# A change to a kernel

A Trainium2 kernel in raw Bass. Each change is traced through the code before it is run; then its result is given, and at the end why.

## The inputs

From the reference program:

~~~python
D_MODEL = 1024
BATCH = 1
SEQ = 256
DEPTH = 2
N_MIXERS = 2
N_META = 16
GRID_W = 64
NA_KH = 8
NA_KW = 16
NA_HEADS = 16
NA_HEAD_DIM = D_MODEL // NA_HEADS
DA_HEADS = 8
DA_HEAD_DIM = D_MODEL // (2 * DA_HEADS)
T5_BUCKETS = 32
T5_MAX_DIST = 128
Q_BLOCK = 128
D_FF = int(math.ceil(8 * D_MODEL / 3 / 128)) * 128
FFN_RES = 0.5
RMS_EPS = 1e-6
N_A_LAYERS = (DEPTH + 1) // 2
N_B_LAYERS = DEPTH // 2
DEPTH_2 = 1
CHUNK = 64
RW_HEADS = 8
RW_HEAD_DIM = 64
RW_WIDTH = RW_HEADS * RW_HEAD_DIM
RW_DECAY_LORA = 64
RW_AAA_LORA = 64
RW_GATE_LORA = 128
RW_GN_EPS = 64e-5
ML_HEADS = 4
ML_HEAD_DIM = 128
ML_WIDTH = ML_HEADS * ML_HEAD_DIM
ML_CONV = 4
ML_NORM_EPS = 1e-5
N_BRANCH = 2
PEER_HEADS = 8
PEER_KEYS = 128
PEER_EXPERTS = PEER_KEYS * PEER_KEYS
PEER_QDIM = 256
PEER_HALF = PEER_QDIM // 2
PEER_TOPK = 16
PEER_TOKEN_BLOCK = 128
RW_COLS = 3 * RW_WIDTH + RW_DECAY_LORA + RW_AAA_LORA + RW_GATE_LORA
ML_COLS = 4 * ML_WIDTH + 2 * ML_HEADS
GATE_COLS = N_BRANCH * D_MODEL
def setup_inputs(seed=0):
    out = dict(first_inputs(seed))
    for name, value in second_inputs(seed + 1).items():
        if name != "x":
            out[name + "_2"] = value
    return out
def setup_inputs(seed=0):
    import zlib
    import numpy as np
    out = dict(_drawn_inputs(seed))
    spreads = {}
    factors = {'da_subln_g': 4.03,
     'norm1_g_2': 6.213,
     'rw_a0_2': 6.694,
     'rw_k_k_2': 36.72,
     'rw_k_a_2': 5.085,
     'rw_gn_w_2': 64.0,
     'rw_gn_b_2': 64.0,
     'ml_conv_q_b_2': 200.0,
     'ml_conv_k_b_2': 200.0,
     'ml_b_i_2': 64.0,
     'ml_norm_w_2': 64.0,
     'gate_b_2': 8.0,
     'norm2_g_2': 50.24,
     'final_g_2': 21.571,
     'rw_w0_2': 4.647,
     'rw_w_up_2': 8.0,
     'ml_conv_q_w_2': 8.0,
     'ml_conv_k_w_2': 8.0,
     'ml_b_f_2': 21.501,
     'peer_w_q_2': 3.575,
     'peer_sub_keys_2': 3.46,
     'peer_u_2': 4.238,
     'peer_v_2': 3.545}
    for name, (base, spread) in spreads.items():
        noise = np.random.default_rng([zlib.crc32(name.encode()), seed]).standard_normal(out[name].shape)
        drawn = base * np.exp(spread * noise) if base else spread * noise
        out[name] = __import__('jax').numpy.asarray(drawn.astype(out[name].dtype))
    for name, factor in factors.items():
        out[name] = (out[name] * factor).astype(out[name].dtype)
    return out
~~~

## The kernel

This version passes the check below. Parts that the changes do not touch are left out, as marked.

~~~python
from contextlib import ExitStack
import numpy as np
import concourse.bass as bass
from concourse import mybir
F32 = mybir.dt.float32
F32R = mybir.dt.float32r
U32 = mybir.dt.uint32
ALU = mybir.AluOpType
ACT = mybir.ActivationFunctionType
AX = mybir.AxisListType
P = 128
D = 1024
KD = D // P
SEQ = 256
META = 16
T = SEQ + META
# ... lines 17 to 31 left out
MH = 4
# ... lines 33 to 35 left out
GN_EPS = 64e-5
LN_EPS = 1e-5
LEVELS = 6
# ... lines 39 to 44 stand in the diff
_at = 0
for _name, _n in [("norm_g", 12 * 8), ("norm1_g", 8), ("norm2_g", 8), ("b_qk", 16), ("b_o", 8), ("mu", 14),
                  ("w0", 4), ("a0", 4), ("k_k", 4), ("k_a", 4), ("r_k", 4), ("cq_w", 16), ("cq_b", 4),
# ... lines 48 to 50 left out
N_COLUMNS = _at
# ... lines 52 to 55 left out
class Tally:
    def __init__(self, sem):
        self.sem = sem
        self.base = 0
    def at(self, k):
        return k + self.base
    def advance(self, k):
        self.base += k
class Chain:
    def __init__(self, eng, tally):
        self.eng, self.tally = eng, tally
# ... lines 67 to 73 left out
        self.n, _, self.cols = ap.shape
        self.marks = marks
    def used(self, slot, turn):
        return turn * (SLOTS * self.marks // self.n) + -(-(slot + 1) * self.marks // self.n)
def plan_ring(stream):
    last, fills, first = [None] * SLOTS, [0] * SLOTS, 0
    for w in stream:
        w.first = first
# ... lines 82 to 87 left out
def back(slot, turn, n):
    return (slot - n, turn) if slot >= n else (slot - n + SLOTS, turn - 1)
# ... lines 90 to 106 left out
def early(index, k):
    return isinstance(index, int) and index < k
def program(nc, a, out, part="all", dump=None):
    dump = dump or {}
    with ExitStack() as whole:
        def sb_in(ctx, name, shape, dt=F32):
            return ctx.enter_context(nc.sbuf_tensor(name, shape, dt))
        def tally(name):
            return Tally(whole.enter_context(nc.semaphore(name)))
        ps = whole.enter_context(nc.psum_tensor("ps", [P, 8, 512], F32))
        ring = sb_in(whole, "ring", [P, SLOTS, SLOT_COLS])
        h = sb_in(whole, "h", [P, KD, T])
        cols = sb_in(whole, "cols", [P, N_COLUMNS])
        ident = sb_in(whole, "ident", [P, P])
# ... lines 121 to 123 left out
        ring_full = [tally(f"ring_full_{s}") for s in range(SLOTS)]
        loaded = tally("loaded")
        stored = tally("stored")
        v_step, a_step, p_step = tally("v_step"), tally("a_step"), tally("p_step")
        mm_done, evac = tally("mm_done"), tally("evac")
        silu_done = tally("silu_done")
# ... lines 130 to 136 stand in the diff
        order = []
        if part != "second":
            for i in range(DEPTH):
                kind = ("na", "da")[i % 2]
# ... lines 141 to 147 stand in the diff
            sp.dma_start(ring[:, slot, 0:w.cols], w.ap[index]).then_inc(ring_full[slot].sem, 16)
        def load_head(sp, w):
            for i in range(min(SLOTS, w.n)):
                if w.held[i] is not None:
                    sp.wait_ge(lo_done.sem, w.held[i] + 1)
                load_item(sp, w, i, i)
        def load_stage(sp, name):
            w = W[name]
            for i, slot, turn in grouped(sp, w.n, SLOTS):
                if early(i, SLOTS):
                    continue
                sp.wait_ge(lo_done.sem, i + (w.first - SLOTS + 1))
# ... lines 160 to 187 stand in the diff
        def linear(name, rhs, kt, ntok, nbuf, take):
            w = W[name]
            outputs = w.n * w.cols // P // kt
            marks = w.marks // outputs
            with ExitStack() as c:
                parts = [sb_in(c, f"{name}_{part}", [P, 2, w.cols], F32R) for part in ("hi", "lo")]
                with nc.Block() as block:
                    @block.sync
                    def _(sp):
                        load_stage(sp, name)
                    @block.scalar
                    def _(act):
                        for i, slot, turn in grouped(act, w.n, SLOTS):
                            take_hi(act, w, parts, i, slot, turn)
                    @block.tensor
                    def _(pe):
                        pe_linear(pe, w, parts, rhs, kt, ntok, nbuf)
                    @block.vector
                    def _(dve):
                        def take_outputs(slot, turn):
                            for m, within in outputs_of(w, kt, slot, turn):
                                dve.wait_ge(mm_done.sem, m * marks + (mm_done.base + marks))
# ... lines 210 to 281 left out
                def _(act):
                    for half in halves:
                        nc.scalar.activation(dst[0][:, half, 0:ntok], src[:, half, 0:ntok], ACT.Copy).then_inc(split_hi.sem, 1)
# ... lines 285 to 299 left out
                    def _(sp):
                        load_stage(sp, name)
                    @block.tensor
                    def _(pe):
                        pe_linear(pe, w, parts, x, KD, ntok, 4)
# ... lines 305 to 345 left out
                sp.dma_start(cols[:, :], a["cols"]).then_inc(loaded.sem, 16)
                sp.dma_start(ident[:, :], a["ident"]).then_inc(loaded.sem, 16)
# ... lines 348 to 356 left out
                def _(sp):
                    sp.dma_start(dump["h"], h[:, :, :]).then_inc(stored.sem, 16)
                    sp.wait_ge(stored.sem, stored.at(16))
# ... lines 360 to 363 left out
    whole, sb_in, tally, ps, h = (env[x] for x in ("whole", "sb_in", "tally", "ps", "h"))
    W, col, ident = (env[x] for x in ("W", "col", "ident"))
    loaded, v_step, mm_done, evac = (env[x] for x in ("loaded", "v_step", "mm_done", "evac"))
    renorm, gate_up, linear, load_stage = (env[x] for x in ("renorm", "gate_up", "linear", "load_stage"))
# ... lines 368 to 374 left out
        x_parts = [sb_in(ctx, f"x_{part}", [P, KD, T], F32R) for part in ("hi", "lo")]
        y = sb_in(ctx, "y", [P, KD, T])
        sq = sb_in(ctx, "sq", [P, KD, T])
        std = sb_in(ctx, "std", [P, T])
        rstd = sb_in(ctx, "rstd", [P, T])
        def row(name, parts, lo=0, hi=None):
# ... lines 381 to 407 left out
                    take = lambda m, bank: nc.vector.tensor_scalar(qk[:, m, :], ps[:, bank, 0:T], env["cols"][:, bass.ds(COLUMNS["b_qk"][0] + m, 1)], None, ALU.add)
# ... lines 409 to 416 left out
                        def _(sp):
                            load_stage(sp, f"{kind}_v")
# ... lines 419 to 422 left out
                                pe.wait_ge(env["lo_done"].sem, w.first + item + 1)
# ... lines 424 to 432 left out
                        def _(act):
                            for item in range(w.n):
                                env["take_hi"](act, w, parts, item, item % SLOTS, item // SLOTS)
# ... lines 436 to 465 left out
                        def _(act):
                            act.wait_ge(s["lam_in"].sem, s["lam_in"].at(1))
                            nc.scalar.activation(small[:, 4:6], small[:, 2:4], ACT.Exp).then_inc(s["lam_exp"].sem, 1)
# ... lines 469 to 631 left out
                    def _(dve):
                        for m in range(8):
                            dve.wait_ge(s["out_turned"].sem, s["out_turned"].at(m + 1))
                            nc.vector.tensor_copy(o_t[:, m, 0:ntok], ps[:, m, 0:ntok]).then_inc(s["out_copied"].sem, 1)
# ... lines 636 to 639 left out
                    take_o = lambda m, bank: nc.vector.tensor_scalar(y[:, m, 0:ntok], ps[:, bank, 0:ntok], env["cols"][:, bass.ds(COLUMNS["b_o"][0] + m, 1)], None, ALU.add)
# ... lines 641 to 645 left out
            def _(sp):
                sp.dma_start(rows[:, :], a["rows_a"]).then_inc(loaded.sem, 16)
                sp.wait_ge(loaded.sem, loaded.at(16))
# ... lines 649 to 664 left out
    sb_in, tally, ps, h, ring, W, col, ident, ones = (
        env[x] for x in ("sb_in", "tally", "ps", "h", "ring", "W", "col", "ident", "ones"))
    loaded, stored, v_step, a_step, mm_done, evac = (env[x] for x in ("loaded", "stored", "v_step", "a_step", "mm_done", "evac"))
    renorm, linear, split, dump = (env[x] for x in ("renorm", "linear", "split", "dump"))
    V, A = nc.vector, nc.scalar
# ... lines 670 to 673 left out
                def _(sp):
                    sp.dma_start(dump[name], src).then_inc(stored.sem, 16)
                    sp.wait_ge(stored.sem, stored.at(16))
# ... lines 677 to 705 left out
            linear("w_in", x_parts, KD, SEQ, 4, lambda m, bank: V.tensor_copy(z[:, m, :], ps[:, bank, 0:SEQ]))
# ... lines 707 to 722 left out
                def _(act):
                    for m in range(16):
                        A.activation(z[:, 30 + m, :], z[:, 30 + m, :], ACT.Sigmoid, bias=col("gate_b", m))
# ... lines 726 to 738 left out
                def _(dve):
                    link = Chain(dve, v_step)
                    V.tensor_copy(both[:, 0:4, :], y_rw[:, :, :])
                    link(V.tensor_copy(both[:, 4:8, :], y_ml[:, :, :]))
            split(both, y_parts, SEQ)
            linear("p_rw", [part[:, 0:4, :] for part in y_parts], 4, SEQ, 4, lambda m, bank: V.tensor_tensor(merged[:, m, :], ps[:, bank, 0:SEQ], z[:, 30 + m, :], ALU.mult))
            linear("p_ml", [part[:, 4:8, :] for part in y_parts], 4, SEQ, 4, lambda m, bank: V.tensor_tensor(merged_ml[:, m, :], ps[:, bank, 0:SEQ], z[:, 38 + m, :], ALU.mult))
            with nc.Block() as block:
                @block.vector
                def _(dve):
                    Chain(dve, v_step)(V.tensor_tensor(merged[:, :, :], merged[:, :, :], merged_ml[:, :, :], ALU.add))
            split(merged, m_parts, SEQ)
            linear("w_out", m_parts, KD, SEQ, 4, lambda m, bank: V.tensor_tensor(h[:, m, 0:SEQ], ps[:, bank, 0:SEQ], h[:, m, 0:SEQ], ALU.add))
# ... lines 752 to 754 left out
    sb_in, tally, ps, col, ident, v_step, a_step, loaded = (
        env[x] for x in ("sb_in", "tally", "ps", "col", "ident", "v_step", "a_step", "loaded"))
    V, A = nc.vector, nc.scalar
    AFTER, NOT_BEFORE, LEVEL, LEVEL_T, EYE = 0, 1, 2, 8, 9
    def flags(*names):
        return [tally("rw_" + n) for n in names]
# ... lines 761 to 834 left out
                    link(V.tensor_scalar(one_less[:, :], env["cols"][:, COLUMNS["k_a"][0]:COLUMNS["k_a"][0] + 4], -1.0, 1.0, ALU.mult, ALU.add))
# ... lines 836 to 838 left out
                def _(pe):
                    for m in range(4):
                        mm = nc.tensor.matmul(ps[:, m, 0:SEQ], head_ones[:, :], tmp[:, m, :], start=True, stop=True)
                    mm.then_inc(kk_sum.sem, 1)
                @block.scalar
                def _(act):
                    act.wait_ge(kk_sum.sem, 1)
                    A.activation(tmp[:, :, :], ps[:, 0:4, 0:SEQ], ACT.Sqrt).then_inc(kk_norm.sem, 1)
# ... lines 847 to 865 left out
                def _(act):
                    A.activation(prev[:, :, :], prev[:, :, :], ACT.Exp).then_inc(grown.sem, 1)
                    A.activation(tmp[:, :, :], level[:, :, :], ACT.Exp, scale=-1.0).then_inc(grown.sem, 1)
                    A.activation(log_decay[:, :, :], level[:, :, :], ACT.Exp).then_inc(grown.sem, 1)
# ... lines 870 to 1024 left out
                def _(act):
                    for ch in range(NCH):
                        act.wait_ge(y_ready.sem, ch + 1)
                        A.activation(y[:, ch, :], ps[:, 2 + ch % 2, 0:256], ACT.Copy).then_inc(y_copied.sem, 1)
# ... lines 1029 to 1056 left out
                def _(act):
                    act.wait_ge(rw_var.sem, 1)
                    A.activation(inv_std, inv_std, ACT.Sqrt).then_inc(rw_std.sem, 1)
# ... lines 1060 to 1089 left out
                def _(act):
                    for m in range(4):
                        act.wait_ge(back_turned.sem, m + 1)
                        A.activation(y_t[:, m, :], ps[:, m, 0:SEQ], ACT.Copy)
def turn_back(nc, env, name, y, y_t):
    ps, ident = env["ps"], env["ident"]
# ... lines 1096 to 1104 left out
        def _(act):
            for m in range(4):
                act.wait_ge(turned.sem, m + 1)
                nc.scalar.activation(y_t[:, m, :], ps[:, m, 0:SEQ], ACT.Copy)
def mlstm(nc, a, env, z, row, masks, gates_if, y_t):
    sb_in, tally, ps, col, ident, ones, v_step, loaded = (
        env[x] for x in ("sb_in", "tally", "ps", "col", "ident", "ones", "v_step", "loaded"))
    V, A = nc.vector, nc.scalar
# ... lines 1113 to 1115 left out
    def flags(*names):
        return [tally("ml_" + n) for n in names]
    with ExitStack() as c:
# ... lines 1119 to 1137 left out
            def _(sp):
                sp.dma_start(causal[:, :], a["causal"]).then_inc(loaded.sem, 16)
                sp.wait_ge(loaded.sem, loaded.at(16))
# ... lines 1141 to 1160 left out
            def _(act):
                act.wait_ge(conv.sem, 1)
                A.activation(k[:, :, :], k[:, :, :], ACT.Silu).then_inc(silu.sem, 1)
                A.activation(q[:, :, :], q[:, :, :], ACT.Silu)
# ... lines 1165 to 1237 left out
        qk_ready, exp_ready, scored, s_turned = flags("qk_ready", "exp_ready", "scored", "s_turned")
# ... lines 1239 to 1272 left out
        local, s_next, within, within_copied, across, mixed = flags("local", "s_next", "within", "within_copied", "across", "mixed")
        two = lambda bank, n: ps[0:n, bank:bank + 2, 0:2 * DV].rearrange("p b (h v) -> p b h v", h=2)
        with nc.Block() as block:
# ... lines 1276 to 1298 left out
            def _(act):
                for ch in range(NCH):
                    act.wait_ge(within.sem, ch + 1)
                    A.activation(mix[:, MH * ch:MH * ch + MH, :].rearrange("p (b h) v -> p b h v", b=2), two(4, CH), ACT.Copy).then_inc(within_copied.sem, 1)
            @block.vector
            def _(dve):
                link = Chain(dve, v_step)
                for ch in range(NCH - 1):
# ... lines 1307 to 1309 left out
                    for hd in range(MH):
                        n = MH * ch + hd
                        last = V.scalar_tensor_tensor(out=state[:, n + MH, :], in0=state[:, n, :], scalar=old[:, n:n + 1],
                                                      in1=ps[:, 2 * (ch % 2) + hd // 2, DV * (hd % 2):DV * (hd % 2) + DV], op0=ALU.mult, op1=ALU.add)
                    last.then_inc(s_next.sem, 1)
                for ch in range(NCH):
                    dve.wait_ge(within_copied.sem, ch + 1)
                    dve.wait_ge(across.sem, ch + 1)
                    for hd in range(MH):
                        n = MH * ch + hd
                        last = V.scalar_tensor_tensor(out=mix[:, n, :], in0=ps[0:CH, 6 + hd // 2, DV * (hd % 2):DV * (hd % 2) + DV],
# ... lines 1321 to 1324 left out
        sq = tok_k[:, :, :].rearrange("p c (h v) -> p (c h) v", h=MH)
        wide = lambda s: s[0:CH].unsqueeze(2).broadcast_to([CH, NG, P])
        with nc.Block() as block:
            @block.scalar
            def _(act):
                A.activation(den[0:CH], mix[:, :, P], ACT.Abs).then_inc(den_abs.sem, 1)
                act.wait_ge(ml_var.sem, 1)
                A.activation(tmp[0:CH], tmp[0:CH], ACT.Sqrt).then_inc(ml_std.sem, 1)
            @block.vector
            def _(dve):
# ... lines 1335 to 1347 left out
                link(V.tensor_tensor(by_head, by_head, wide(inv), ALU.mult))
                link(V.tensor_tensor(y[:, :, :], y[:, :, :], row("ml_w", CH).unsqueeze(1).broadcast_to([CH, NCH, ML]), ALU.mult))
                link(V.tensor_tensor(y[:, :, :], y[:, :, :], tok_o[:, :, :], ALU.mult))
# ... lines 1351 to 1358 stand in the diff
    def flags(*names):
# ... lines 1360 to 1395 stand in the diff
                    for tb in range(2):
                        for n in range(SETS):
# ... lines 1398 to 1418 stand in the diff
                            for n in range(SETS):
                                last = V.max(top[:, n, lo], src[n])
# ... lines 1421 to 1427 left out
                        for hd in range(PH):
                            last = V.tensor_tensor(cand[:, hd, :].rearrange("p (a b) -> p a b", a=TOPK),
                                                   top[:, 2 * hd, :].unsqueeze(2).broadcast_to([P, TOPK, TOPK]),
                                                   top[:, 2 * hd + 1, :].unsqueeze(1).broadcast_to([P, TOPK, TOPK]), ALU.add)
                        link(last)
# ... lines 1433 to 1475 stand in the diff
            def _(sp):
                sp.dma_start(iota[:, :], a["iota"]).then_inc(loaded.sem, 16)
                sp.wait_ge(loaded.sem, loaded.at(16))
# ... lines 1479 to 1535 stand in the diff
                    sp.dma_start(ring[:, 2 * r, 0:D], w.ap[j * 2]).then_inc(ring_full[2 * r].sem, 16)
                    sp.wait_ge(lo_v.sem, j - (PAIRS - 1))
# ... lines 1538 to 1554 stand in the diff
                    for k in range(KD):
                        for n, (left, right) in enumerate(TERMS):
                            mm = nc.tensor.matmul(ps[:, 4 + b, 0:SEQ], u_parts[left][:, P * k:P * k + P], x_parts[right][:, k, :],
# ... lines 1558 to 1565 stand in the diff
                    slot = 2 * r + (kind == "v")
                    act.wait_ge(ring_full[slot].sem, turn * 16 + 16 * (w.fills_before[slot] + 1))
                    parts, used, done = (u_parts, u_done, hi_u) if kind == "u" else (v_parts, v_done, hi_v)
                    if not early(j, 1):
                        act.wait_ge(used.sem, j)
                    A.activation(parts[0][:, :], ring[:, slot, 0:D], ACT.Copy).then_inc(done.sem, 1)
                def finish(j, b, r, turn):
                    act.wait_ge(u_done.sem, j + 1)
                    if not early(j, 2):
# ... lines 1575 to 1585 stand in the diff
                    parts, hi, lo = (u_parts, hi_u, lo_u) if kind == "u" else (v_parts, hi_v, lo_v)
                    dve.wait_ge(hi.sem, j + 1)
                    V.tensor_tensor(parts[1][:, :], ring[:, 2 * r + (kind == "v"), 0:D], parts[0][:, :].bitcast(F32),
# ... lines 1589 to 1595 stand in the diff
                        dve.wait_ge(v_done.sem, j - 1)
                    V.tensor_copy(active[0][:, b, :], product[:, b, :]).then_inc(active_hi_done.sem, 1)
                    dve.wait_ge(active_hi_done.sem, j + 1)
# ... lines 1599 to 1612 stand in the diff
            def _(pe):
                for n in range(4):
                    tb, hf = divmod(n, 2)
# ... lines 1616 to 1619 left out
            def _(act):
                for n in range(4):
                    tb, hf = divmod(n, 2)
# ... lines 1623 to 1626 left out
        with nc.Block() as block:
            @block.sync
            def _(sp):
                sp.dma_start(final_g, a["final_g"]).then_inc(loaded.sem, 16)
                for tb in range(2):
                    sp.wait_ge(finished.sem, tb + 1)
                    sp.dma_start(out[P * tb:P * tb + P, :], x_tok[:, tb, :]).then_inc(stored.sem, 16)
# ... lines 1634 to 1660 left out
    n, _, k, _ = t.shape
# ... lines 1662 to 1665 left out
    n, _, k, _ = t.shape
# ... lines 1667 to 1672 left out
    pos = np.concatenate([np.arange(META, T), np.arange(META)])
# ... lines 1674 to 1679 left out
    con = np.ascontiguousarray
# ... lines 1681 to 1694 left out
    at = np.arange(SEQ)
# ... lines 1696 to 1722 left out
def second_arrays(i, out):
    con = np.ascontiguousarray
# ... lines 1725 to 1728 left out
    out["p_rw"] = con(stream_items(i["p_rw_2"][0], 2))
    out["p_ml"] = con(stream_items(i["p_ml_2"][0], 2))
    out["w_out"] = con(stream_items(i["w_out_2"][0], 1))
# ... lines 1732 to 1738 stand in the diff
    gn = np.stack([i["rw_gn_w_2"][0], i["rw_gn_b_2"][0]]).reshape(2, 4, 2, CH).transpose(2, 0, 1, 3)
    out["gn_rows"] = con(np.repeat(gn, CH, 0).reshape(P, 2 * 256))
# ... lines 1741 to 1753 left out
    at = np.arange(P)
# ... lines 1755 to 1767 left out
~~~

## The check

Each version is built for the chip and then run in the instruction-level simulator with its race detector on. The run must end, and the outputs must be finite and agree with the reference within bounds. A version can fail by a data race, a semaphore race, a deadlock, NaN or inf, wrong values, a read of memory that it has not written, or a refusal by the build. The simulator fills memory that was never written with NaN and refuses most reads of bytes that still belong to an earlier tile.

## Change 1, to the kernel above

~~~diff
--- before.py
+++ after.py
@@ -39,6 +39,8 @@
 PH = 8
 TOPK = 16
 NKEY = 128
+EARLY = 46
+LATE = NKEY - EARLY
 SLOTS = 4
 SLOT_COLS = 11 * P
 COLUMNS = {}
@@ -130,7 +132,8 @@
         hi_done, lo_done, hidden_hi = tally("hi_done"), tally("lo_done"), tally("hidden_hi")
         squared, summed, var_ready, std_ready = (tally(x) for x in ("squared", "summed", "var_ready", "std_ready"))
         marks = {"na_qk": 16, "na_v": 8, "na_o": 8, "da_qk": 16, "da_v": 8, "da_o": 8, "w_in": Z_TILES,
-                 "p_rw": 8, "p_ml": 8, "w_out": 8, "peer_q": 16, "peer_uv": 2 * NKEY}
+                 "p_rw": 8, "p_ml": 8, "w_out": 8, "peer_q": 16, "peer_u_early": EARLY, "peer_v_early": EARLY,
+                 "peer_uv_late": 2 * LATE}
         for n in range(2 * DEPTH):
             marks[f"gate_up_{n}"], marks[f"down_{n}"] = 2 * KF, 2 * KD
         W = {name: Weights(a[name], n) for name, n in marks.items()}
@@ -141,7 +144,7 @@
                 order += [f"gate_up_{2 * i}", f"down_{2 * i}", f"{kind}_qk", f"{kind}_v", f"{kind}_o",
                           f"gate_up_{2 * i + 1}", f"down_{2 * i + 1}"]
         if part != "first":
-            order += ["w_in", "p_rw", "p_ml", "w_out", "peer_q", "peer_uv"]
+            order += ["w_in", "p_rw", "p_ml", "w_out", "peer_q", "peer_u_early", "peer_v_early", "peer_uv_late"]
         plan_ring([W[name] for name in order])
         follows = dict(zip(order, order[1:]))
         def load_item(sp, w, index, slot):
@@ -160,28 +163,28 @@
                 load_item(sp, w, i, slot)
             if name in follows:
                 load_head(sp, W[follows[name]])
-        def take_hi(act, w, parts, i, slot, turn):
+        def take_hi(act, w, parts, i, slot, turn, nparts=2):
             act.wait_ge(ring_full[slot].sem, turn * 16 + 16 * (w.fills_before[slot] + 1))
-            if not early(i, 2):
-                act.wait_ge(mm_done.sem, w.used(*back(slot, turn, 2)) + mm_done.base)
-            nc.scalar.activation(parts[0][:, slot % 2, 0:w.cols], ring[:, slot, 0:w.cols], ACT.Copy).then_inc(hi_done.sem, 1)
-        def take_lo(dve, w, parts, i, slot):
-            dve.wait_ge(hi_done.sem, i + (w.first + 1))
-            nc.vector.tensor_tensor(parts[1][:, slot % 2, 0:w.cols], ring[:, slot, 0:w.cols],
-                                    parts[0][:, slot % 2, 0:w.cols].bitcast(F32), ALU.subtract).then_inc(lo_done.sem, 1)
-        def pe_linear(pe, w, parts, rhs, kt, ntok, nbuf):
+            if not early(i, nparts):
+                act.wait_ge(mm_done.sem, w.used(*back(slot, turn, nparts)) + mm_done.base)
+            nc.scalar.activation(parts[0][:, slot % nparts, 0:w.cols], ring[:, slot, 0:w.cols], ACT.Copy).then_inc(hi_done.sem, 1)
+        def take_lo(eng, w, parts, i, slot, nparts=2):
+            eng.wait_ge(hi_done.sem, i + (w.first + 1))
+            eng.tensor_tensor(parts[1][:, slot % nparts, 0:w.cols], ring[:, slot, 0:w.cols],
+                              parts[0][:, slot % nparts, 0:w.cols].bitcast(F32), ALU.subtract).then_inc(lo_done.sem, 1)
+        def pe_linear(pe, w, parts, rhs, kt, ntok, nbuf, bank0=0, nparts=2):
             per_item = w.cols // P
             for i, slot, turn in grouped(pe, w.n, SLOTS):
                 pe.wait_ge(lo_done.sem, i + (w.first + 1))
                 for t in range(per_item):
                     within, k = divmod(slot * per_item + t, kt)
                     m = turn * (SLOTS * per_item // kt) + within
-                    bank = within % nbuf
+                    bank = bank0 + within % nbuf
                     if k == 0 and not early(m, nbuf):
                         pe.wait_ge(evac.sem, m + (evac.base - nbuf + 1))
                     cols = slice(t * P, (t + 1) * P)
                     for n, (left, right) in enumerate(((0, 0), (0, 1), (1, 0))):
-                        mm = nc.tensor.matmul(ps[:, bank, 0:ntok], parts[left][:, slot % 2, cols], rhs[right][:, k, 0:ntok],
+                        mm = nc.tensor.matmul(ps[:, bank, 0:ntok], parts[left][:, slot % nparts, cols], rhs[right][:, k, 0:ntok],
                                               start=(k == 0 and n == 0), stop=(k == kt - 1 and n == 2))
                     if k == kt - 1 or t == per_item - 1:
                         mm.then_inc(mm_done.sem, 1)
@@ -1351,8 +1354,10 @@
         turn_back(nc, env, "ml", y, y_t)
 def peer(nc, a, out, env, save):
     sb_in, tally, ps, h, ring, W, ident, ones = (env[x] for x in ("sb_in", "tally", "ps", "h", "ring", "W", "ident", "ones"))
-    loaded, stored, v_step, mm_done = (env[x] for x in ("loaded", "stored", "v_step", "mm_done"))
-    renorm, linear, ring_full = (env[x] for x in ("renorm", "linear", "ring_full"))
+    loaded, stored, v_step, mm_done, evac = (env[x] for x in ("loaded", "stored", "v_step", "mm_done", "evac"))
+    renorm, linear, ring_full, load_stage = (env[x] for x in ("renorm", "linear", "ring_full", "load_stage"))
+    lo_done = env["lo_done"]
+    take_hi, take_lo, pe_linear = (env[x] for x in ("take_hi", "take_lo", "pe_linear"))
     V, A = nc.vector, nc.scalar
     SETS = 2 * PH
     SEL = PH * TOPK
@@ -1360,36 +1365,41 @@
         return [tally("peer_" + n) for n in names]
     with ExitStack() as ctx:
         x_parts = [sb_in(ctx, f"tok_{part}", [P, KD, SEQ], F32R) for part in ("hi", "lo")]
+        G_early = sb_in(ctx, "gate_map_early", [P, SEQ, EARLY])
         with ExitStack() as c:
-            x = sb_in(c, "tok", [P, KD, SEQ])
             iota = sb_in(c, "iota_k", [P, TOPK])
-            sq = sb_in(c, "sq_p", [P, KD, SEQ])
-            std, rstd = sb_in(c, "std_p", [P, SEQ]), sb_in(c, "rstd_p", [P, SEQ])
             q = sb_in(c, "peer_qs", [P, SETS, SEQ])
             keys = sb_in(c, "sub_keys", [P, SETS, NKEY])
+            with nc.Block() as block:
+                @block.sync
+                def _(sp):
+                    sp.dma_start(keys[:, :, :], a["sub_keys"].rearrange("p (s k) -> p s k", s=SETS)).then_inc(loaded.sem, 16)
+                    sp.dma_start(iota[:, :], a["iota"][:, 0:TOPK]).then_inc(loaded.sem, 16)
+                    sp.wait_ge(loaded.sem, loaded.at(32))
+            loaded.advance(32)
+            with ExitStack() as normed:
+                x = sb_in(normed, "tok", [P, KD, SEQ])
+                sq = sb_in(normed, "sq_p", [P, KD, SEQ])
+                std, rstd = sb_in(normed, "std_p", [P, SEQ]), sb_in(normed, "rstd_p", [P, SEQ])
+                renorm(None, None, None, ("norm2_g", 0), x, x_parts, SEQ, sq, std, rstd)
+            linear("peer_q", x_parts, KD, SEQ, 4, lambda m, bank: V.tensor_copy(q[:, m, :], ps[:, bank, 0:SEQ]))
+            second_score = sb_in(c, "second_score", [P, SETS, NKEY])
             rest = sb_in(c, "rest", [P, SETS, NKEY])
             top = sb_in(c, "peer_top", [P, SETS, TOPK])
             idx = sb_in(c, "peer_idx", [P, SETS, TOPK], U32)
             idx_f = sb_in(c, "peer_idx_f", [P, SETS, TOPK])
             cand = sb_in(c, "cand", [P, PH, TOPK * TOPK])
             cand_rest = sb_in(c, "cand_rest", [P, PH, TOPK * TOPK])
-            best = sb_in(c, "best", [P, PH, TOPK])
+            hot = cand_rest[:, :, :].rearrange("p h (k a) -> p (h k) a", a=TOPK)
+            best = sb_in(c, "best", [P, 2, PH, TOPK])
             pos = sb_in(c, "pos", [P, PH, TOPK], U32)
             half = sb_in(c, "half", [P, 2, SEL], U32)
             half_f = sb_in(c, "half_f", [P, 2, SEL])
-            hot = sb_in(c, "hot", [P, SEL, TOPK])
             sel = sb_in(c, "sel", [P, 2, 3, SEL])
-            total = sb_in(c, "peer_total", [P, PH])
-            with nc.Block() as block:
-                @block.sync
-                def _(sp):
-                    sp.dma_start(keys[:, :, :], a["sub_keys"].rearrange("p (s k) -> p s k", s=SETS)).then_inc(loaded.sem, 16)
-                    sp.dma_start(iota[:, :], a["iota"][:, 0:TOPK]).then_inc(loaded.sem, 16)
-                    sp.wait_ge(loaded.sem, loaded.at(32))
-            loaded.advance(32)
-            renorm(None, None, None, ("norm2_g", 0), x, x_parts, SEQ, sq, std, rstd)
-            linear("peer_q", x_parts, KD, SEQ, 4, lambda m, bank: V.tensor_copy(q[:, m, :], ps[:, bank, 0:SEQ]))
-            scored, picked, exp_in, exp_out = flags("scored", "picked", "exp_in", "exp_out")
+            total = sb_in(c, "peer_total", [P, 2, PH])
+            u_parts = [sb_in(c, f"u_early_{part}", [P, SLOTS, D], F32R) for part in ("hi", "lo")]
+            w = W["peer_u_early"]
+            scored, score_kept, picked, exp_in, exp_out = flags("scored", "score_kept", "picked", "exp_in", "exp_out")
             with nc.Block() as block:
                 @block.tensor
                 def _(pe):
@@ -1398,21 +1408,47 @@
                             mm = nc.tensor.matmul(ps[:, 4 * tb + n // 4, NKEY * (n % 4):NKEY * (n % 4) + NKEY], q[:, n, P * tb:P * tb + P],
                                                   keys[:, n, :], start=True, stop=True)
                         mm.then_inc(scored.sem, 1)
+                    pe.wait_ge(score_kept.sem, 1)
+                    pe_linear(pe, w, u_parts, x_parts, KD, SEQ, 4, bank0=4, nparts=SLOTS)
+                    pe.wait_ge(picked.sem, 1)
                     for tb in range(2):
-                        pe.wait_ge(picked.sem, tb + 1)
                         for j in range(3):
-                            nc.tensor.transpose(ps[:, 4 * tb, P * j:P * j + P], sel[:, tb, j, :], ident[:, :])
+                            nc.tensor.transpose(ps[:, tb, P * j:P * j + P], sel[:, tb, j, :], ident[:, :])
+                @block.sync
+                def _(sp):
+                    load_stage(sp, "peer_u_early")
+                @block.gpsimd
+                def _(pool):
+                    for i, slot, _turn in grouped(pool, w.n, SLOTS):
+                        take_lo(pool, w, u_parts, i, slot, SLOTS)
                 @block.scalar
                 def _(act):
-                    for tb in range(2):
-                        act.wait_ge(exp_in.sem, tb + 1)
-                        A.activation(best[:, :, :], best[:, :, :], ACT.Exp).then_inc(exp_out.sem, 1)
+                    def take_gelu(j, slot):
+                        act.wait_ge(mm_done.sem, j + (mm_done.base + 1))
+                        A.activation(G_early[:, :, bass.ds(j, 1)].rearrange("p t j -> p (t j)"), ps[:, 4 + slot, 0:SEQ],
+                                     ACT.Gelu).then_inc(evac.sem, 1)
+                    act.wait_ge(scored.sem, 2)
+                    A.activation(second_score[:, :, :].rearrange("p (b s) k -> p b (s k)", b=4), ps[:, 4:8, :],
+                                 ACT.Copy).then_inc(score_kept.sem, 1)
+                    for i, slot, turn in grouped(act, w.n, SLOTS):
+                        if isinstance(i, int) and i == SLOTS * (EARLY // SLOTS):
+                            act.wait_ge(exp_in.sem, 2)
+                            A.activation(best[:, :, :, :], best[:, :, :, :], ACT.Exp).then_inc(exp_out.sem, 1)
+                        take_hi(act, w, u_parts, i, slot, turn, SLOTS)
+                        if not early(i, 2):
+                            take_gelu(i - 2, (slot - 2) % SLOTS)
+                    for j in (EARLY - 2, EARLY - 1):
+                        take_gelu(j, j % SLOTS)
                 @block.vector
                 def _(dve):
                     link = Chain(dve, v_step)
                     for tb in range(2):
                         dve.wait_ge(scored.sem, tb + 1)
-                        score = [ps[:, 4 * tb + n // 4, NKEY * (n % 4):NKEY * (n % 4) + NKEY] for n in range(SETS)]
+                        if tb == 0:
+                            score = [ps[:, n // 4, NKEY * (n % 4):NKEY * (n % 4) + NKEY] for n in range(SETS)]
+                        else:
+                            dve.wait_ge(score_kept.sem, 1)
+                            score = [second_score[:, n, :] for n in range(SETS)]
                         for passes in (0, 8):
                             lo = slice(passes, passes + 8)
                             src = score if passes == 0 else [rest[:, n, :] for n in range(SETS)]
@@ -1433,43 +1469,46 @@
                         for passes, src in ((0, cand), (8, cand_rest)):
                             lo = slice(passes, passes + 8)
                             for hd in range(PH):
-                                last = V.max(best[:, hd, lo], src[:, hd, :])
+                                last = V.max(best[:, tb, hd, lo], src[:, hd, :])
                             link(last)
                             for hd in range(PH):
-                                last = V.max_index(pos[:, hd, lo], best[:, hd, lo], src[:, hd, :])
+                                last = V.max_index(pos[:, hd, lo], best[:, tb, hd, lo], src[:, hd, :])
                                 if passes == 0:
-                                    last = V.match_replace(cand_rest[:, hd, :], best[:, hd, lo], cand[:, hd, :], -3.0e38)
+                                    last = V.match_replace(cand_rest[:, hd, :], best[:, tb, hd, lo], cand[:, hd, :], -3.0e38)
                             link(last)
-                        link(V.tensor_copy(total[:, :], best[:, :, 0]))
-                        V.tensor_tensor(best[:, :, :], best[:, :, :], total[:, :].unsqueeze(2).broadcast_to([P, PH, TOPK]), ALU.subtract).then_inc(exp_in.sem, 1)
+                        link(V.tensor_copy(total[:, tb, :], best[:, tb, :, 0]))
+                        V.tensor_tensor(best[:, tb, :, :], best[:, tb, :, :], total[:, tb, :].unsqueeze(2).broadcast_to([P, PH, TOPK]), ALU.subtract).then_inc(exp_in.sem, 1)
                         flat_pos = pos[:, :, :].rearrange("p h k -> p (h k)")
                         V.tensor_scalar(half[:, 0, :], flat_pos, 4, None, ALU.logical_shift_right)
                         link(V.tensor_scalar(half[:, 1, :], flat_pos, 15, None, ALU.bitwise_and))
                         link(V.tensor_copy(half_f[:, :, :], half[:, :, :]))
                         for e in range(2):
-                            link(V.tensor_tensor(hot[:, :, :], half_f[:, e, :].unsqueeze(2).broadcast_to([P, SEL, TOPK]),
+                            link(V.tensor_tensor(hot, half_f[:, e, :].unsqueeze(2).broadcast_to([P, SEL, TOPK]),
                                                  iota[:, 0:TOPK].unsqueeze(1).broadcast_to([P, SEL, TOPK]), ALU.is_equal))
                             for hd in range(PH):
                                 hh = hot[:, TOPK * hd:TOPK * hd + TOPK, :]
                                 last = V.tensor_tensor(hh, hh, idx_f[:, 2 * hd + e, :].unsqueeze(1).broadcast_to([P, TOPK, TOPK]), ALU.mult)
                             link(last)
-                            link(V.tensor_reduce(sel[:, tb, e, :], hot[:, :, :], AX.X, ALU.add))
-                        dve.wait_ge(exp_out.sem, tb + 1)
-                        link(V.tensor_reduce(total[:, :], best[:, :, :], AX.X, ALU.add))
-                        link(V.reciprocal(total[:, :], total[:, :]))
-                        last = V.tensor_tensor(sel[:, tb, 2, :].rearrange("p (h k) -> p h k", h=PH), best[:, :, :],
-                                               total[:, :].unsqueeze(2).broadcast_to([P, PH, TOPK]), ALU.mult)
-                        last.then_inc(picked.sem, 1)
-                        dve.wait_ge(picked.sem, tb + 1)
+                            link(V.tensor_reduce(sel[:, tb, e, :], hot, AX.X, ALU.add))
+                    dve.wait_ge(exp_out.sem, 1)
+                    link(V.tensor_reduce(total[:, :, :], best[:, :, :, :], AX.X, ALU.add))
+                    link(V.reciprocal(total[:, :, :], total[:, :, :]))
+                    for tb in range(2):
+                        last = V.tensor_tensor(sel[:, tb, 2, :].rearrange("p (h k) -> p h k", h=PH), best[:, tb, :, :],
+                                               total[:, tb, :].unsqueeze(2).broadcast_to([P, PH, TOPK]), ALU.mult)
+                    last.then_inc(picked.sem, 1)
+            mm_done.advance(w.n)
+            evac.advance(w.n)
             save("sel", sel[:, :, :, :])
-        G = sb_in(ctx, "gate_map", [P, SEQ, NKEY])
-        hots_i, hots_j, gated, spread, g_copied = flags("hots_i", "hots_j", "gated", "spread", "g_copied")
+        G_late = sb_in(ctx, "gate_map_late", [P, SEQ, LATE])
+        hots_i, hots_j, gated, spread, g_copied, g_applied = flags("hots_i", "hots_j", "gated", "spread", "g_copied", "g_applied")
+        NB = 3
         TG = SEQ // 4
         build = ExitStack()
         sel_t = sb_in(build, "sel_t", [P, 3, SEQ])
         iota = sb_in(build, "iota", [P, P])
-        hot_i, hot_j = sb_in(build, "hot_i", [P, 2, 4, P]), sb_in(build, "hot_j", [P, 2, 4, P])
-        gated_i = sb_in(build, "gated_i", [P, 2, 4, P])
+        hot_i, hot_j = sb_in(build, "hot_i", [P, NB, 4, P]), sb_in(build, "hot_j", [P, NB, 4, P])
+        gated_i = sb_in(build, "gated_i", [P, NB, 4, P])
         iota4 = iota[:, :].unsqueeze(1).broadcast_to([P, 4, P])
         with nc.Block() as block:
             @block.sync
@@ -1479,57 +1518,105 @@
             @block.scalar
             def _(act):
                 for tb in range(2):
-                    A.activation(sel_t[:, :, P * tb:P * tb + P], ps[:, 4 * tb, 0:3 * P].rearrange("p (j t) -> p j t", j=3), ACT.Copy)
+                    A.activation(sel_t[:, :, P * tb:P * tb + P], ps[:, tb, 0:3 * P].rearrange("p (j t) -> p j t", j=3), ACT.Copy)
         loaded.advance(16)
         with nc.Block() as block:
             def spread_out(col_of):
                 return col_of.unsqueeze(2).broadcast_to([P, 4, P])
             @block.vector
             def _(dve):
-                for g, b, _turn in grouped(dve, TG, 2):
-                    if not early(g, 2):
-                        dve.wait_ge(spread.sem, g - 1)
+                def apply(g, b):
+                    dve.wait_ge(spread.sem, g + 1)
+                    gelus = G_early[:, bass.ds(g * 4, 4), :]
+                    V.tensor_tensor(gelus, gelus, ps[:, b, :].rearrange("p (t j) -> p t j", t=4)[:, :, 0:EARLY], ALU.mult).then_inc(g_applied.sem, 1)
+                for g, b, _turn in grouped(dve, TG, NB):
+                    if not early(g, NB):
+                        dve.wait_ge(spread.sem, g - (NB - 1))
                     V.tensor_tensor(hot_i[:, b, :, :], iota4, spread_out(sel_t[:, 0, bass.ds(g * 4, 4)]), ALU.is_equal).then_inc(hots_i.sem, 1)
                     V.tensor_tensor(hot_j[:, b, :, :], iota4, spread_out(sel_t[:, 1, bass.ds(g * 4, 4)]), ALU.is_equal).then_inc(hots_j.sem, 1)
+                    if not early(g, 2):
+                        apply(g - 2, (b - 2) % NB)
+                for g in (TG - 2, TG - 1):
+                    apply(g, g % NB)
             @block.gpsimd
             def _(pool):
-                for g, b, _turn in grouped(pool, TG, 2):
+                for g, b, _turn in grouped(pool, TG, NB):
                     pool.wait_ge(hots_i.sem, g + 1)
-                    if not early(g, 2):
-                        pool.wait_ge(spread.sem, g - 1)
+                    if not early(g, NB):
+                        pool.wait_ge(spread.sem, g - (NB - 1))
                     nc.gpsimd.tensor_tensor(gated_i[:, b, :, :], hot_i[:, b, :, :], spread_out(sel_t[:, 2, bass.ds(g * 4, 4)]),
                                             ALU.mult).then_inc(gated.sem, 1)
             @block.tensor
             def _(pe):
-                for g, b, _turn in grouped(pe, TG, 2):
+                for g, b, _turn in grouped(pe, TG, NB):
                     pe.wait_ge(gated.sem, g + 1)
                     pe.wait_ge(hots_j.sem, g + 1)
-                    if not early(g, 2):
-                        pe.wait_ge(g_copied.sem, g - 1)
+                    if not early(g, NB):
+                        pe.wait_ge(g_copied.sem, g - (NB - 1))
+                        pe.wait_ge(g_applied.sem, g - (NB - 1))
                     for n in range(4):
                         mm = nc.tensor.matmul(ps[:, b, P * n:P * n + P], gated_i[:, b, n, :], hot_j[:, b, n, :], start=True, stop=True)
                     mm.then_inc(spread.sem, 1)
             @block.scalar
             def _(act):
-                for g, b, _turn in grouped(act, TG, 2):
+                for g, b, _turn in grouped(act, TG, NB):
                     act.wait_ge(spread.sem, g + 1)
-                    A.activation(G[:, bass.ds(g * 4, 4), :], ps[:, b, :].rearrange("p (t j) -> p t j", t=4), ACT.Copy).then_inc(g_copied.sem, 1)
+                    A.activation(G_late[:, bass.ds(g * 4, 4), :], ps[:, b, :].rearrange("p (t j) -> p t j", t=4)[:, :, EARLY:NKEY], ACT.Copy).then_inc(g_copied.sem, 1)
         build.close()
+        TERMS = ((0, 0), (0, 1), (1, 0))
+        early_hi = flags("early_active_hi")[0]
+        early_lo = flags("early_active")[0]
+        w = W["peer_v_early"]
+        with ExitStack() as c:
+            parts = [sb_in(c, f"v_early_{part}", [P, 2, D], F32R) for part in ("hi", "lo")]
+            gated_gelu = [sb_in(c, f"gated_gelu_{part}", [P, 2, SEQ], F32R) for part in ("hi", "lo")]
+            with nc.Block() as block:
+                @block.sync
+                def _(sp):
+                    load_stage(sp, "peer_v_early")
+                @block.scalar
+                def _(act):
+                    for i, slot, turn in grouped(act, w.n, SLOTS):
+                        take_hi(act, w, parts, i, slot, turn)
+                @block.vector
+                def _(dve):
+                    for j, slot, _turn in grouped(dve, w.n, SLOTS):
+                        b = slot % 2
+                        value = G_early[:, :, bass.ds(j, 1)].rearrange("p t j -> p (t j)")
+                        if not early(j, 2):
+                            dve.wait_ge(mm_done.sem, j + (mm_done.base - 1))
+                        V.tensor_copy(gated_gelu[0][:, b, :], value).then_inc(early_hi.sem, 1)
+                        dve.wait_ge(early_hi.sem, j + 1)
+                        V.tensor_tensor(gated_gelu[1][:, b, :], value, gated_gelu[0][:, b, :].bitcast(F32), ALU.subtract).then_inc(early_lo.sem, 1)
+                        take_lo(dve, w, parts, j, slot)
+                @block.tensor
+                def _(pe):
+                    for j, slot, _turn in grouped(pe, w.n, SLOTS):
+                        b = slot % 2
+                        pe.wait_ge(early_lo.sem, j + 1)
+                        pe.wait_ge(lo_done.sem, j + (w.first + 1))
+                        for tb in range(2):
+                            for hf in range(2):
+                                for n, (left, right) in enumerate(TERMS):
+                                    mm = nc.tensor.matmul(ps[:, 2 * tb + hf, :], gated_gelu[left][:, b, P * tb:P * tb + P],
+                                                          parts[right][:, b, 512 * hf:512 * hf + 512], start=early(j, 1) and n == 0,
+                                                          stop=False, skip_group_check=True)
+                        mm.then_inc(mm_done.sem, 1)
+        mm_done.advance(w.n)
         u_done, v_done, gelu_done, active_hi_done, active_done, product_done = flags(
             "u_done", "v_done", "gelu_done", "active_hi", "active", "product")
         hi_u, hi_v, lo_u, lo_v = flags("hi_u", "hi_v", "lo_u", "lo_v")
-        w = W["peer_uv"]
+        w = W["peer_uv_late"]
         main = ExitStack()
         u_parts, v_parts = ([sb_in(main, f"{n}_{part}", [P, D], F32R) for part in ("hi", "lo")] for n in "uv")
         active = [sb_in(main, f"active_{part}", [P, 2, SEQ], F32R) for part in ("hi", "lo")]
         gelu = sb_in(main, "gelu", [P, 2, SEQ])
         product = sb_in(main, "product", [P, 2, SEQ])
-        TERMS = ((0, 0), (0, 1), (1, 0))
         PAIRS = SLOTS // 2
         with nc.Block() as block:
             @block.sync
             def _(sp):
-                for j, r, _turn in grouped(sp, NKEY, PAIRS):
+                for j, r, _turn in grouped(sp, LATE, PAIRS):
                     if early(j, PAIRS):
                         continue
                     sp.wait_ge(lo_u.sem, j - (PAIRS - 1))
@@ -1538,17 +1625,17 @@
                     sp.dma_start(ring[:, 2 * r + 1, 0:D], w.ap[j * 2 + 1]).then_inc(ring_full[2 * r + 1].sem, 16)
             @block.tensor
             def _(pe):
-                def expert_sum(j, b, first, final):
+                def expert_sum(j, b, final):
                     pe.wait_ge(lo_v.sem, j + 1)
                     pe.wait_ge(active_done.sem, j + 1)
                     for tb in range(2):
                         for hf in range(2):
                             for n, (left, right) in enumerate(TERMS):
                                 mm = nc.tensor.matmul(ps[:, 2 * tb + hf, :], active[left][:, b, P * tb:P * tb + P],
-                                                      v_parts[right][:, 512 * hf:512 * hf + 512], start=first and n == 0,
+                                                      v_parts[right][:, 512 * hf:512 * hf + 512], start=False,
                                                       stop=final and n == 2, skip_group_check=True)
                     mm.then_inc(v_done.sem, 1)
-                for j, b, _turn in grouped(pe, NKEY, 2):
+                for j, b, _turn in grouped(pe, LATE, 2):
                     pe.wait_ge(lo_u.sem, j + 1)
                     if not early(j, 2):
                         pe.wait_ge(gelu_done.sem, j - 1)
@@ -1558,8 +1645,8 @@
                                                   start=(k == 0 and n == 0), stop=(k == KD - 1 and n == 2))
                     mm.then_inc(u_done.sem, 1)
                     if not early(j, 1):
-                        expert_sum(j - 1, 1 - b, early(j, 2), False)
-                expert_sum(NKEY - 1, (NKEY - 1) % 2, False, True)
+                        expert_sum(j - 1, 1 - b, False)
+                expert_sum(LATE - 1, (LATE - 1) % 2, True)
             @block.scalar
             def _(act):
                 def split_hi(kind, j, r, turn):
@@ -1575,11 +1662,11 @@
                         act.wait_ge(product_done.sem, j - 1)
                     A.activation(gelu[:, b, :], ps[:, 4 + b, 0:SEQ], ACT.Gelu).then_inc(gelu_done.sem, 1)
                     split_hi("v", j, r, turn)
-                for j, r, turn in grouped(act, NKEY, PAIRS):
+                for j, r, turn in grouped(act, LATE, PAIRS):
                     split_hi("u", j, r, turn)
                     if not early(j, 1):
                         finish(j - 1, 1 - r, *((r - 1, turn) if r else (PAIRS - 1, turn - 1)))
-                finish(NKEY - 1, (NKEY - 1) % 2, (NKEY - 1) % PAIRS, (NKEY - 1) // PAIRS)
+                finish(LATE - 1, (LATE - 1) % 2, (LATE - 1) % PAIRS, (LATE - 1) // PAIRS)
             @block.vector
             def _(dve):
                 def split_lo(kind, j, r):
@@ -1589,7 +1676,7 @@
                                     ALU.subtract).then_inc(lo.sem, 1)
                 def finish(j, b, r):
                     dve.wait_ge(gelu_done.sem, j + 1)
-                    V.tensor_tensor(product[:, b, :], gelu[:, b, :], G[:, :, bass.ds(j, 1)].rearrange("p t j -> p (t j)"),
+                    V.tensor_tensor(product[:, b, :], gelu[:, b, :], G_late[:, :, bass.ds(j, 1)].rearrange("p t j -> p (t j)"),
                                     ALU.mult).then_inc(product_done.sem, 1)
                     dve.wait_ge(product_done.sem, j + 1)
                     if not early(j, 2):
@@ -1599,14 +1686,15 @@
                     V.tensor_tensor(active[1][:, b, :], product[:, b, :], active[0][:, b, :].bitcast(F32),
                                     ALU.subtract).then_inc(active_done.sem, 1)
                     split_lo("v", j, r)
-                for j, r, _turn in grouped(dve, NKEY, PAIRS):
+                for j, r, _turn in grouped(dve, LATE, PAIRS):
                     split_lo("u", j, r)
                     if not early(j, 1):
                         finish(j - 1, 1 - r, 1 - r)
-                finish(NKEY - 1, (NKEY - 1) % 2, (NKEY - 1) % 2)
+                finish(LATE - 1, (LATE - 1) % 2, (LATE - 1) % 2)
         main.close()
-        x_tok = G[:, 0:2 * D // NKEY, :].rearrange("p a b -> p (a b)").rearrange("p (b d) -> p b d", b=2)
-        spare = G[:, 2 * D // NKEY:4 * D // NKEY + 1, :].rearrange("p a b -> p (a b)")
+        room = G_late[:, :, :].rearrange("p t j -> p (t j)")
+        x_tok = room[:, 0:2 * D].rearrange("p (b d) -> p b d", b=2)
+        spare = room[:, 2 * D:4 * D + 8]
         h_turned = flags("h_turned")[0]
         with nc.Block() as block:
             @block.tensor
@@ -1732,7 +1820,8 @@
     out["peer_q"] = con(stream_items(i["peer_w_q_2"][0], 1))
     u = i["peer_u_2"][0].reshape(NKEY, NKEY, KD, P).transpose(1, 3, 2, 0).reshape(NKEY, P, D)
     v = i["peer_v_2"][0].reshape(NKEY, NKEY, D).transpose(1, 0, 2)
-    out["peer_uv"] = con(np.stack([u, v], 1).reshape(2 * NKEY, P, D))
+    out["peer_u_early"], out["peer_v_early"] = con(u[0:EARLY]), con(v[0:EARLY])
+    out["peer_uv_late"] = con(np.stack([u[EARLY:], v[EARLY:]], 1).reshape(2 * LATE, P, D))
     out["sub_keys"] = con(i["peer_sub_keys_2"][0].transpose(3, 0, 1, 2).reshape(P, 16 * NKEY))
     out["decay_a_up"] = con(np.concatenate([i["rw_w_up_2"][0], i["rw_a_up_2"][0]], 0))
     out["g_up"] = con(i["rw_g_up_2"][0].reshape(P, 4, 2, CH).transpose(0, 2, 1, 3).reshape(P, RW))
~~~

### Trace

1. The diff in order.
   - Constants: `EARLY`=46, `LATE`=82.
   - Streams: `peer_uv` is split into `peer_u_early` (46 items), `peer_v_early` (46) and `peer_uv_late` (164).
   - `take_hi`, `take_lo`, `pe_linear`: `nparts`, `bank0` and an engine argument.
   - Selection block: `G_early`, `second_score`, `u_parts` with four slots, `best`/`total` per token block, `hot` aliased on `cand_rest`, PE/SP/Pool/ACT work on banks 4-7, transposes moved to banks 0-1, and `score_kept`.
   - Map building: `NB`=3, `G_late`, `g_applied`, and `apply` on DVE.
   - A new early expert block accumulates in banks 0-3. The late block runs over 82 with `start=False`.
   - The tail takes its room from `G_late`. The host arrays are split.

2. Space. In the selection phase, ctx holds 16384 + 47104 = 63488 bytes. The c buffers are 64 + 16384 + 8192 + 8192 + 8192 + 3072 + 16384 + 1024 + 512 + 2048 + 3072 + 64 + 32768 = 99968, giving 163456. The old late phase held x_parts 16384 + G 131072 + main buffers 24576 = 172032. The new map phase is 16384 + 47104 + 83968 + 22016 = 169472, and the new late phase is again 172032. The peak does not grow past the passing kernel's 172032.

3. Ring. Does 46, not a multiple of 4, break slots? Items 44 and 45 fall in slots 0 and 1, and items 42 and 43 are last in slots 2 and 3. `load_head` waits on `w.held[i] + 1`, and `ring_full` uses `fills_before`, both per slot. The planner body is partly left out, but it takes a stream of arbitrary sizes. In `load_stage`, item 20 waits for `lo_done` ≥ first+17, which means item 16 is split. `lo` itself waits for `hi`, so both readers of the slot are finished.

4. Early u split with `nparts`=4. For item 4, `back(0,1,4)` gives (0,0) and `used` gives 1, so item 0 is multiplied. For item 45 (slot 1, turn 11), `back` gives (1,10), `used` = 42, item 41. `take_lo` inherits this through `hi_done`. The new Pool operands are ring and `u_parts`, both SBUF, so the ban on PSUM is respected. Consecutive Pool instructions have no data dependence on one another. The Trainium skill does not say whether Pool rounds an F32R output; the low part is a small residue in any case.

5. PE and evacuation. For `peer_u_early`, `within` = slot and `m` = item, with banks 4+slot. Item 4 waits for `evac` ≥ base+1, item 0's Gelu. ACT at i=2 takes j=0 from bank 4; at i=45 it takes j=43, bank 7; the tail takes 44 and 45 from banks 4 and 5. That is 46 increments of `evac` and 46 of `mm_done`, matching both `advance(w.n)` calls.

6. Do scores in banks 4-7 get overwritten? PE waits for `score_kept` ≥ 1, which ACT raises after copying all four banks. ACT started only at `scored` ≥ 2. DVE reads banks 0-3 for tb=0 and `second_score` for tb=1 after `score_kept`. These are separate banks.

7. Could the exp placement deadlock? ACT stops before item 44 for `exp_in` ≥ 2. DVE reaches the second increment needing only `scored` and `score_kept`, both raised earlier. ACT then raises `exp_out`, DVE writes the weights and raises `picked`, and PE reaches that wait after its linear work. The placement needs item 44 to arrive as an integer. `grouped` is left out, and a remainder of two after eleven groups of four is naturally unrolled. The printed lines show no cycle.

8. Aliased `hot`. It is written after the second `max_index` pass over `cand_rest` is linked. The next `match_replace` into `cand_rest` for tb=1 follows the linked reduce of `hot`. The shapes are [P,128,16] both ways. `best` is indexed by tb, so the in-place exp meets no later writer. `total` is rewritten only after `exp_out`. The transposes hit banks 0-1 after `picked`, when DVE's score reads are over.

9. Map building, TG=64, NB=3. Group 3 on bank 0 waits for `spread` ≥ 1, `g_copied` ≥ 1 and `g_applied` ≥ 1. Group 30 (bank 0) waits for 28, that is group 27. The last group, 63, uses bank 0, and DVE then applies 61 from bank 1; the tail does 62 on bank 2 and 63 on bank 0. DVE applies g-2 before it generates g+1, and PE needs g_applied only for g-3, so there is no cycle. The `hot_i`, `hot_j` and `gated_i` reuse is covered by `spread`.

10. Do ACT and DVE meet on one bank? Both `g_copied`'s copy and `apply` wait only for `spread` ≥ g+1, and both read bank b: columns 46-127 and 0-45 of each token. No line orders them. The Trainium skill's PSUM page says two engines reading one bank and quadrant together also collide on silicon. DVE usually reads two groups later, but that is timing, not a wait. The two accesses are reads of disjoint bytes, so no value hazard exists in the ordinary race sense. Whether the simulator flags read against read is not shown. This one stays open.

11. Early expert block. For j=2, DVE waits for `mm_done` ≥ base+1, item 0, before rewriting `gated_gelu` half 0. ACT's v split waits likewise. PE waits for both low parts. At j=0 each of banks 0-3 gets one full-bank `start=True`; afterwards every matmul adds. The late block continues with `start=False`, while its u products start only in banks 4-5, so the written-bits of 0-3 survive the block boundary. VectorE and ScalarE do not touch them between.

12. Indices. `G_early` column j pairs with u[j], v[j]. `G_late` column j is key 46+j, as `u[EARLY:]` and columns `EARLY:NKEY` agree. All 128 keys are summed once. At the end of the late block, 81%2=1 and 81//2=40, consistent with grouping.

13. Tail. `x_tok` takes 2048 columns, and `spare` takes 2056 where it had 2176. Its users are partly left out. `final_g` of 1024 plus one scratch row fits, with eight columns over. The room is 20992, inside `G_late`, which was fully written and whose readers ended at the block.

14. Weighing. Values, counts and slot reuse come out consistent. The riskiest new access is the paired PSUM read in step 10. PE's write to that bank is closed by the two waits on `g_copied` and `g_applied`, leaving only read beside read. A smaller risk is the shortened `spare`. The forecast is a pass, with a bank conflict as the main alternative.

Verdict before the run: it passes the check (chance of passing: 68 in 100).

### Result

The version failed with a data race.

~~~text
PsumBankConflict: PSUM bank conflict (core 0): Activation READ(ps) and the earlier DVE READ(ps) both use PSUM bank 0, partitions 0-31, and nothing orders them: the earlier instruction is DVE instruction #1940 and engine Activation is only synchronized with DVE instructions through #1935.
Prior Instruction I-14035 : DVE TensorTensor wait:S[peer_spread]>=1 out=[dt.float32@gate_map_early_set:[[11776, 128], [1, 184]]] in=[dt.float32@gate_map_early_set:[[11776, 128], [1, 184]], dt.float32@ps_set:[[4096, 128], [128, 4], [1, 46]]] op=AluOpType.mult  update:S[peer_g_applied]++1
Current Instruction I-14272 : ACT Activation wait:S[peer_spread]>=1 out=[dt.float32@gate_map_late_set:[[20992, 128], [1, 328]]] in=[dt.float32@ps_set+46:[[4096, 128], [128, 4], [1, 82]], 0, 1, 0] func=ActivationFunctionType.Copy  update:S[peer_g_copied]++1
~~~

## Trying a fix

Step 10 found it: the earlier read, DVE #1940 (I-14035), is `apply`; the later, I-14272, is ACT's copy. Both wait on `peer_spread`, and ACT is synchronized with DVE only through #1935. `apply` must wait for its group's `g_copied`, which ACT raises after `spread`.

~~~diff
--- before.py
+++ after.py
@@ -1527,5 +1527,5 @@
             def _(dve):
                 def apply(g, b):
-                    dve.wait_ge(spread.sem, g + 1)
+                    dve.wait_ge(g_copied.sem, g + 1)
                     gelus = G_early[:, bass.ds(g * 4, 4), :]
                     V.tensor_tensor(gelus, gelus, ps[:, b, :].rearrange("p (t j) -> p t j", t=4)[:, :, 0:EARLY], ALU.mult).then_inc(g_applied.sem, 1)
~~~

Group g's bank now passes from PE to ACT to DVE, and PE's `g_applied` wait returns it before group g+3. ACT never waits on `apply` of its own group, so no cycle appears; DVE applies g-2, whose hots were already made. Counts and space are unchanged. The early and late expert blocks after the map, and the shorter `spare`, may still hide a fault, but their printed waits agree, so a pass is likely. Chance of passing: 84 in 100.

The patched version passed the check.

The pass confirms that the patch cures the fault: each bank goes from PE to ACT to DVE, and only the overlap of those two reads is given up. "`apply` must wait" is too strong: ACT's copy could wait on `g_applied` at g+1 instead. PE's `g_copied` wait is now implied by its `g_applied` wait, but harmless. The helper `grouped` and some users of `spare` are left out, so for them the text rests on the pass alone. The patched version was not run on a chip.

## Why change 1 failed

The deciding rule is on the Trainium skill's PSUM page: two engines on one bank and quadrant at once collide, reads against reads and disjoint columns included, and colliding readers mostly get wrong data. Before the change ACT was the only reader of these banks in the map-building block, and PE's wait on `g_copied` kept the next write off.

The trace in hindsight. Step 10 reached the exact pair and left it open. Its clause that "no value hazard exists in the ordinary race sense" was no ground for safety: on a chip such reads collide when they meet, and can return wrong data.

"Whether the simulator flags read against read is not shown" was an unsafe ground for a pass: the collision rule that the step itself cited was reason enough to forecast a failure, although the printed check does not name bank conflicts. Step 14 rightly said that PE's two waits leave "only read beside read", yet forecast a pass with that pair unordered.

The counts of step 9 and the written-bits argument of step 11 hold, and the passing run showed no second fault behind the first.

To carry over. When a change lets a second engine access a PSUM bank in the same 32-partition quadrant, even only to read, look for a wait, or a chain of waits through other engines, that orders the two accesses. A shared wait on the producer, disjoint columns or a lag in program order does not replace it.
